# A change to a kernel

A Trainium2 kernel in Tile for eight cores. Each change is traced through the code before it is run; then its result is given, and at the end why.

## The inputs

From the reference program:

~~~python
D_MODEL = 1024
BATCH = 1
SEQ = 2048
DEPTH = 1
N_Q_HEADS = 16
N_KV_HEADS = 2
HEAD_DIM = 64
Q_GROUP = N_Q_HEADS // N_KV_HEADS
ATTN_WIDTH = N_Q_HEADS * HEAD_DIM
KV_WIDTH = N_KV_HEADS * HEAD_DIM
WINDOW = 128
BLOCK = 128
NEG_INF = -1e30
NUM_BUCKETS = 32
MAX_DISTANCE = 128
POOL_WINDOWS = (2, 4, 8, 16)
N_POOL_GROUPS = 4
POOL_WIDTH = D_MODEL
POOL_GROUP_WIDTH = POOL_WIDTH // N_POOL_GROUPS
DEEPNORM_ALPHA = (2 * DEPTH) ** 0.25
DEEPNORM_BETA = (8 * DEPTH) ** -0.25
LN_EPS = 1e-5
SPLITS = (ATTN_WIDTH, KV_WIDTH, KV_WIDTH, ATTN_WIDTH, POOL_WIDTH, POOL_WIDTH, D_MODEL, D_MODEL)
IN_WIDTH = sum(SPLITS)
kernel_name = "hybrid_swa_sink_pool_deepnorm_adaln"
_drawn_inputs = setup_float32
def setup_float32(seed: int = 0) -> dict:
    key = jax.random.key(0)
    ks = jax.random.split(key, 16)
    f32 = jnp.float32
    n = lambda k, shape: jax.random.normal(k, shape, f32)
    return {
        "x": n(ks[0], (BATCH, SEQ, D_MODEL)),
        "c": n(ks[1], (BATCH, D_MODEL)),
        "rel_bias": 0.5 * n(ks[2], (NUM_BUCKETS, N_Q_HEADS)),
        "w_ada": 0.1 * D_MODEL ** -0.5 * n(ks[3], (DEPTH, D_MODEL, 3 * D_MODEL)),
        "b_ada": 0.01 * n(ks[4], (DEPTH, 3 * D_MODEL)),
        "w_in": D_MODEL ** -0.5 * n(ks[5], (DEPTH, D_MODEL, IN_WIDTH)),
        "sinks": n(ks[6], (DEPTH, N_Q_HEADS)),
        "w_pool_mix": POOL_GROUP_WIDTH ** -0.5 * n(ks[7], (DEPTH, N_POOL_GROUPS, POOL_GROUP_WIDTH, POOL_GROUP_WIDTH)),
        "pool_scale": 1.0 + 0.1 * n(ks[8], (DEPTH, POOL_WIDTH)),
        "w_attn_proj": DEEPNORM_BETA * ATTN_WIDTH ** -0.5 * n(ks[9], (DEPTH, ATTN_WIDTH, D_MODEL)),
        "w_pool_proj": DEEPNORM_BETA * POOL_WIDTH ** -0.5 * n(ks[10], (DEPTH, POOL_WIDTH, D_MODEL)),
        "w_out": DEEPNORM_BETA * D_MODEL ** -0.5 * n(ks[11], (DEPTH, D_MODEL, D_MODEL)),
        "ln_gain": 1.0 + 0.02 * n(ks[12], (DEPTH, D_MODEL)),
        "ln_bias": 0.02 * n(ks[13], (DEPTH, D_MODEL)),
    }
def setup_float32(seed=0):
    import zlib
    import numpy as np
    out = dict(_drawn_inputs(seed))
    spreads = {}
    factors = {'c': 4.439,
     'rel_bias': 8.0,
     'w_ada': 4.447,
     'b_ada': 8.0,
     'sinks': 8.0,
     'pool_scale': 7.063,
     'w_attn_proj': 3.191,
     'ln_gain': 2.89,
     'ln_bias': 2.747}
    for name, (base, spread) in spreads.items():
        noise = np.random.default_rng([zlib.crc32(name.encode()), seed]).standard_normal(out[name].shape)
        drawn = base * np.exp(spread * noise) if base else spread * noise
        out[name] = __import__('jax').numpy.asarray(drawn.astype(out[name].dtype))
    for name, factor in factors.items():
        out[name] = (out[name] * factor).astype(out[name].dtype)
    return out
def setup_inputs():
    return {k: jnp.asarray(v).astype(jnp.bfloat16) for k, v in setup_float32(0).items()}
~~~

## The kernel

This version passes the check below.

~~~python
import math
import ml_dtypes
import numpy as np
from concourse import bass, mybir
from concourse.libnrt import (
    PhysicalAddress,
    get_dma_mask_from_physical,
    logical_to_physical_core_id,
)
F32 = mybir.dt.float32
BF16 = mybir.dt.bfloat16
U16 = mybir.dt.uint16
ACT = mybir.ActivationFunctionType
ALU = mybir.AluOpType
D = 1024
KC = 8
H = 16
ALPHA = 2.0 ** 0.25
EPS = 1e-5
BIG = 1e30
NWIN = 11
NPOOL = 5
PIECES = ((0, 64), (64, 64), (128, 64), (192, 32), (224, 32))
NP = len(PIECES)
class InOrder:
    def __init__(self, tc, engine):
        self._tc = tc
        self._engine = engine
    def __getattr__(self, name):
        call = getattr(self._engine, name)
        def issue(*args, **kwargs):
            return self._tc.keep_in_program_order(call(*args, **kwargs))
        return issue
WINDOWS = (2, 4, 8, 16)
AXES = ("core_a", "core_b", "hbm")
def input_shard_spec():
    return {
        "w_ada": (None, None, AXES),
        "b_ada": (None, AXES),
    }
def _bucket(dist):
    d = np.maximum(dist, 1).astype(np.float32)
    large = 16 + (np.log(d / np.float32(16)) / np.float32(math.log(128 / 16)) * np.float32(16)).astype(np.int32)
    large = np.minimum(large, 31)
    return np.where(dist < 16, dist, large)
def _constants():
    m = np.arange(256)
    onehot = -(np.arange(32)[:, None] == _bucket(m % 128)[None, :]).astype(np.float32)
    shifted = [np.concatenate([np.roll(onehot, a, axis=1), np.tile(np.arange(4) == a, (32, 1))], axis=1) for a in range(4)]
    onehot = np.concatenate(shifted, axis=0)
    i = np.arange(128)
    upper = (i[None, :] > i[:, None]).astype(np.float32)
    consts = np.zeros((128, 128 * 4), np.float32)
    half = 0.5 * (i[:, None] % 64 == i[None, :] % 64)
    quart = 0.25 * (i[:, None] % 32 == i[None, :] % 32)
    pairs = np.concatenate([half / 512, quart], axis=1).astype(np.float32)
    consts[:, 0:128] = np.eye(128)
    consts[:, 128:256] = upper
    consts[:, 256:384] = upper.T
    consts[:, 384:512] = 1.0 - upper.T
    perpid = np.zeros((8, 66), np.float32)
    for p in range(8):
        for g, w in enumerate(WINDOWS):
            t = np.arange(16)
            perpid[p, g * 16:(g + 1) * 16] = w / np.minimum(t + 1, w) if p == 0 else 1.0
        perpid[p, 64] = 0.0 if p == 0 else 1.0
        perpid[p, 65] = BIG if p == 0 else 0.0
    return (
        onehot.astype(ml_dtypes.bfloat16),
        consts.astype(ml_dtypes.bfloat16),
        upper.astype(np.uint16),
        perpid,
        pairs,
    )
def kernel(tc, ins, outs):
    nc = tc.nc
    pe, act, dve, pool, sp = (InOrder(tc, e) for e in (nc.tensor, nc.scalar, nc.vector, nc.gpsimd, nc.sync))
    out = outs[0]
    x, c, rel_bias = ins["x"], ins["c"], ins["rel_bias"]
    w_in = ins["w_in"][0]
    onehot_np, consts_np, upper_np, perpid_np, pairs_np = _constants()
    onehot_d = nc.inline_tensor(onehot_np, name="k_onehot")
    consts_d = nc.inline_tensor(consts_np, name="k_consts")
    upper_d = nc.inline_tensor(upper_np, name="k_upper")
    perpid_d = nc.inline_tensor(perpid_np, name="k_perpid")
    pairs_d = nc.inline_tensor(pairs_np, name="k_pairs")
    import contextlib
    es = contextlib.ExitStack()
    with es:
        sb = es.enter_context(tc.sbuf_pool(name="sb", bufs=1))
        ps = es.enter_context(tc.psum_pool(name="ps", bufs=1))
        def T(shape, dt, name, **kw):
            return sb.tile(shape, dt, name=name, **kw)
        PO = tc.keep_in_program_order
        idle = T([128, 512], BF16, "idle")
        nc.vector.memset(idle[:], 0.0)
        def keep_warm(n):
            wp = ps.tile([128, 512], F32, name="warm_ps", tag="pt", bufs=1)
            for i in range(n):
                pe.matmul(wp[:], idle[:, 0:128], idle[:], start=(i == 0), stop=(i == n - 1))
        warm = T([1, 1], F32, "warm")
        nc.vector.memset(warm[:], 0.0)
        act.activation(warm[:], warm[:], ACT.Tanh)
        c_sb = T([128, 8], BF16, "c_sb")
        nc.sync.dma_start(c_sb[:], c[0, :].rearrange("(p j) -> p j", j=8))
        wada = T([128, 8, 384], BF16, "wada", tag="tm")
        wada_v = ins["w_ada"][0].rearrange("(p j) n -> p j n", j=8)
        for i in range(2):
            nc.sync.dma_start(wada[:, 4 * i:4 * i + 4, :], wada_v[:, 4 * i:4 * i + 4, :])
        rb4 = T([128, H], BF16, "rb4")
        act.dma_start(rb4[:], rel_bias[:, :].unsqueeze(0).to_broadcast([4, 32, H]))
        onehot = T([128, 260], BF16, "onehot")
        act.dma_start(onehot[:], onehot_d[:, :])
        bada = T([128, 3], BF16, "bada")
        with nc.allow_non_contiguous_dma(reason="small vector"):
            act.dma_start(bada[:], ins["b_ada"][0, :].rearrange("(f p) -> p f", p=128))
        ident_t = T([128, 128], BF16, "ident")
        act.dma_start(ident_t[:], consts_d[:, 0:128])
        ident = ident_t[:]
        masks = T([128, 3, 128], BF16, "masks")
        mgt = masks[:, 0, :]
        mTp = masks[:, 1, :]
        mTc = masks[:, 2, :]
        pid = nc.sync.partition_id()
        xt = T([128, 3, D], BF16, "xt")
        x0 = x[0]
        sp.dma_start(xt[:, 1:3, :], x0[bass.ds(pid * 256, 256), :].rearrange("(t p) d -> p t d", p=128))
        w_kv = T([128, 8, 256], BF16, "w_kv")
        perpid = T([128, 66], F32, "perpid")
        upper = T([128, 128], U16, "upper")
        sinks = T([128, H], BF16, "sinks")
        flag = perpid[:, 64:65]
        negflag = perpid[:, 65:66]
        def wtile(name):
            return sb.tile([128, 8, 512], BF16, name=name, tag="win", bufs=NWIN)
        class W:
            def __init__(self, name, src):
                v = src.rearrange("(k p) n -> p k n", p=128)
                self.v = v
                self.name = name
                self.h = []
            def load(self, i, pieces=1, t=None):
                t = wtile(self.name) if t is None else t
                self.h.append(t)
                n = 512 // pieces
                for q in range(pieces):
                    PO(nc.sync.dma_start(t[:, :, q * n:(q + 1) * n], self.v[:, :, i * 512 + q * n:i * 512 + (q + 1) * n]))
            def col(self, k, c0, n=128):
                return self.h[c0 // 512][:, k, c0 % 512:c0 % 512 + n]
        w_q = W("w_q", w_in[:, 0:1024])
        wq0 = wtile("w_q")
        w_q.h.append(wq0)
        sp.dma_start(wq0[:, :, 0:256], w_q.v[:, :, 0:256])
        th_c = T([128, 8], F32, "th_c")
        silc = T([128, 8], F32, "silc")
        silb = T([128, 8], BF16, "silb")
        act.activation(th_c[:], c_sb[:], ACT.Tanh, scale=0.5)
        dve.scalar_tensor_tensor(silc[:], th_c[:], 1.0, c_sb[:], ALU.add, ALU.mult)
        dve.tensor_scalar(silb[:], silc[:], 0.5, None, ALU.mult)
        negb1 = T([128, H, 128], BF16, "negb1")
        rbd = T([128, 4, H], BF16, "rbd")
        dve.tensor_tensor(rbd[:], rb4[:].unsqueeze(1).to_broadcast([128, 4, H]), onehot[:, 256:260].unsqueeze(2).to_broadcast([128, 4, H]), ALU.mult)
        def bias_block(jb):
            bp = ps.tile([128, 32, H], F32, name="bias_ps", tag="ssgg"[jb], bufs=2 + jb // 2)
            for jj in range(0, 32, 4):
                j = jb * 32 + jj
                pe.matmul(bp[:, jj:jj + 4, :], onehot[:, 128 - j:256 - j], rbd[:], start=True, stop=True)
            src = bp[:].rearrange("p j h -> p h j")
            dst = negb1[:, :, jb * 32:(jb + 1) * 32]
            if jb < 2:
                act.copy(dst, src)
            else:
                dve.tensor_copy(dst, src)
        keep_warm(10)
        bias_block(0)
        mod_ps = ps.tile([128, 3], F32, name="mod_ps", tag="g", bufs=3)
        for f in range(3):
            for j in range(8):
                pe.matmul(mod_ps[:, f:f + 1], wada[:, j, f * 128:(f + 1) * 128], silb[:, j:j + 1], start=(j == 0), stop=(j == 7))
        mine = T([128, 3], F32, "mine")
        dve.tensor_tensor(mine[:], mod_ps[:], bada[:], ALU.add)
        every = T([128, 8, 3], F32, "every")
        w_ag = W("w_ag", w_in[:, 1280:2304])
        w_pin = W("w_pin", w_in[:, 2304:3328])
        w_pg = W("w_pg", w_in[:, 3328:4352])
        w_ma = W("w_ma", w_in[:, 4352:5376])
        w_mp = W("w_mp", w_in[:, 5376:6400])
        w_ap = W("w_ap", ins["w_attn_proj"][0])
        w_pp = W("w_pp", ins["w_pool_proj"][0])
        w_out = W("w_out", ins["w_out"][0])
        h_out = T([128, 3, 128], BF16, "h_out")
        hr = T([128, 3, 128], BF16, "hr")
        first = contextlib.ExitStack()
        cc = first.enter_context(tc.collective(replica_groups=[list(range(8))], shared_outs=[every[:], hr[:]], sems=2))
        recv, recv_halo = cc.sems
        cc.remote_dma_broadcast_einops(every[:], mine[:], remote_sem=recv, repeat="R p f -> S p R f")
        PO(nc.gpsimd.tensor_copy(wq0[:, 0, 256:257], mine[:, 0:1]))
        cc.wait_inc(recv, 16, acquire=[every[:]])
        def send_halo():
            for arm in tc.SwitchCoreId([mybir.EngineType.Pool], n=128):
                rank = arm.logical % 8
                base = arm.logical - rank
                phys = [logical_to_physical_core_id(base + r, arm.node_id_4) for r in range(8)]
                nxt = phys[(rank + 1) % 8]
                pa = PhysicalAddress.from_phys(nxt, node_id=arm.node_id_4)
                masks_ = [get_dma_mask_from_physical(phys[r], phys[(r + 1) % 8]) for r in range(8)]
                width = min(bin(m).count("1") for m in masks_)
                lanes = [b for b in range(16) if masks_[rank] >> b & 1]
                lanes = lanes[::len(lanes) // width][:width]
                cc.remote_dma(
                    hr[:], h_out[:], remote_sem=recv_halo, pid=pa.pnc, routing_id=pa.rid,
                    dma_engine_mask=sum(1 << b for b in lanes),
                )
                cc.wait_inc(recv_halo, width, acquire=[hr[:]])
        sp.dma_start(wq0[:, :, 256:512], w_q.v[:, :, 256:512])
        sp.dma_start(w_kv[:], w_in[:, 1024:1280].rearrange("(k p) n -> p k n", p=128))
        PO(nc.sync.dma_start(perpid[:], perpid_d[bass.ds(pid, 1), :].to_broadcast([128, 66])))
        sp.dma_start(sinks[:], ins["sinks"][0:1, :].to_broadcast([128, H]))
        sp.dma_start(upper[:], upper_d[:, :])
        sp.dma_start(masks[:], consts_d[:, 128:512].rearrange("p (a b) -> p a b", a=3))
        w_q.load(1, 2)
        w_ag.load(0)
        ev = every[:].rearrange("p r f -> p (r f)")
        gcol = T([128, 8], BF16, "gcol")
        gbc = T([128, D], BF16, "gbc")
        gate_row = tc.dram_tile([1, D], BF16, name="gate_row")
        pool.tensor_scalar(gcol[:], ev[:, 16:24], 1.0, 0.5 / ALPHA, ALU.add, ALU.mult)
        with nc.allow_non_contiguous_dma(reason="small vector"):
            pool.dma_start(gate_row[0, :].rearrange("(k p) -> p k", p=128), gcol[:])
        negsink = T([128, H], F32, "negsink")
        for jb in range(1, 4):
            bias_block(jb)
        groups = (((0, 1), "s", 2), ((2, 3), "s", 2), ((4,), "pt", 1), ((5, 6, 7), "g", 3))
        xt_of = {}
        for ks, tag, bufs in groups:
            g_ = ps.tile([128, len(ks), 256], BF16, name="xT_ps", tag=tag, bufs=bufs)
            for n, k in enumerate(ks):
                xt_of[k] = g_[:, n, :]
                for t in range(2):
                    pe.transpose(g_[:, n, t * 128:(t + 1) * 128], xt[:, 1 + t, k * 128:(k + 1) * 128], ident)
        kA = T([128, 256], BF16, "kA")
        kB = T([128, 256], BF16, "kB")
        kBh = T([128, 128], BF16, "kBh")
        vv = T([128, 2, 128], BF16, "vv")
        scol = T([128, 8], F32, "scol")
        dve.tensor_scalar(scol[:], ev[:, 8:16], 1.0, None, ALU.add)
        uT = T([128, KC, 384], BF16, "uT")
        korder = (2, 0, 3, 1, 5, 6, 4, 7)
        for k in (0, 1, 4):
            act.activation(uT[:, k, 128:384], xt_of[k], ACT.Identity, bias=ev[:, k:k + 1], scale=scol[:, k:k + 1])
        for k in (2, 3, 5, 6, 7):
            dve.tensor_scalar(uT[:, k, 128:384], xt_of[k], scol[:, k:k + 1], ev[:, k:k + 1], ALU.mult, ALU.add)
        def keys_values():
            k_ps = ps.tile([128, 256], F32, name="k_ps", tag="g", bufs=3)
            for k in range(KC):
                pe.matmul(k_ps[:], w_kv[:, k, 0:128], uT[:, k, 128:384], start=(k == 0), stop=(k == 7))
            act.copy(h_out[:, 0, :], k_ps[:, 128:256])
            dve.tensor_copy(kA[:], k_ps[:])
            dve.tensor_copy(h_out[:, 2, :].rearrange("p (k t) -> p k t", k=8), uT[:, :, 368:384])
            dve.tensor_scalar(negsink[:], sinks[:], -1.0, None, ALU.mult)
            dve.tensor_copy(kB[64:128, :], kA[0:64, :])
            dve.tensor_copy(kB[0:64, :], kA[64:128, :])
            v_ps = ps.tile([128, 2, 128], F32, name="v_ps", tag="g", bufs=3)
            for t in (1, 0):
                for k in range(KC):
                    pe.matmul(v_ps[:, t, :], uT[:, k, 128 + t * 128:256 + t * 128], w_kv[:, k, 128:256], start=(k == 0), stop=(k == 7))
            act.mul(h_out[:, 1, :], v_ps[:, 1, :], 0.5)
            act.mul(vv[:], v_ps[:], 0.5)
            send_halo()
        def halo():
            pool.tensor_copy(kBh[64:128, :], hr[0:64, 0, :])
            pool.tensor_copy(kBh[0:64, :], hr[64:128, 0, :])
            pool.tensor_copy(uT[:, :, 112:128], hr[:, 2, :].rearrange("p (k t) -> p k t", k=8))
        negb0 = T([128, H, 128], BF16, "negb0", tag="negb0")
        mfl = T([128, 128], BF16, "mfl")
        pool.tensor_scalar(mfl[:], mgt, negflag, None, ALU.mult)
        pool.tensor_tensor(negb0[:, 0:8, :], negb1[:, 0:8, :], mfl[:].unsqueeze(1).to_broadcast([128, 8, 128]), ALU.add)
        qT = T([128, 8, 256], BF16, "qT", tag="qy")
        sga = T([128, 8, 256], BF16, "sga")
        sgp = T([128, 8, 256], BF16, "sgp")
        tm = T([128, 8, 2, 256], F32, "tm")
        pin = T([128, 8, 272], BF16, "pin")
        pooled = T([128, 8, 256], BF16, "pooled")
        gaT = T([128, 8, 256], BF16, "gaT")
        gpT = T([128, 8, 256], BF16, "gpT")
        pscale = T([128, 8], F32, "pscale")
        def dense_mm(wt, cp):
            pt = ps.tile([128, 2, 256], F32, name="dense_ps", tag="g", bufs=3)
            for a in range(2):
                for k in korder:
                    pe.matmul(pt[:, a, :], wt.col(k, cp * 256 + a * 128), uT[:, k, 128:384], start=(k == korder[0]), stop=(k == korder[-1]))
            return pt
        def u_q(cp):
            pt = dense_mm(w_q, cp)
            def evac():
                act.mul(qT[:, 2 * cp:2 * cp + 2, :], pt[:], -0.125)
            return evac
        def u_gate(wl, dst, cp):
            pt = dense_mm(wl, cp)
            def evac():
                tg = sb.tile([128, 2, 256], F32, name="tg", tag="tg", bufs=2)
                act.activation(tg[:], pt[:], ACT.Tanh, scale=0.5)
                return lambda: dve.scalar_tensor_tensor(dst[:, 2 * cp:2 * cp + 2, :], tg[:], 1.0, pt[:], ALU.add, ALU.mult)
            return evac
        def u_m(wl, which, cp):
            pt = dense_mm(wl, cp)
            def evac():
                act.activation(tm[:, 2 * cp:2 * cp + 2, which, :], pt[:], ACT.Tanh, scale=0.5)
            return evac
        def u_pin(gi):
            pts = []
            wpin = sb.tile([128, 2, 256], BF16, name="wpin", tag="wpin", bufs=2)
            for ch in (2 * gi, 2 * gi + 1):
                pt = ps.tile([128, 272], F32, name="pin_ps", tag="g", bufs=3)
                for k in range(KC):
                    pe.matmul(pt[:], w_pin.col(k, ch * 128), uT[:, k, 112:384], start=(k == 0), stop=(k == 7))
                pts.append(pt)
                act.copy(pin[:, ch, :], pt[:])
                act.mul(wpin[:, ch % 2, :], pt[:, 16:272], float(WINDOWS[gi]))
            def evac():
                two = pin[:, 2 * gi:2 * gi + 2, :]
                pool.tensor_scalar(two[:, :, 0:16], two[:, :, 0:16], flag, None, ALU.mult)
                w = 1
                lo = 0
                src = two
                while w < WINDOWS[gi]:
                    nxt = sb.tile([128, 2, 272], F32, name="ptree", tag="ptree", bufs=2)
                    pool.tensor_tensor(nxt[:, :, lo + w:272], src[:, :, lo + w:272], src[:, :, lo:272 - w], ALU.add)
                    lo += w
                    w *= 2
                    src = nxt
                corr = perpid[:, gi * 16:(gi + 1) * 16].unsqueeze(1).to_broadcast([128, 2, 16])
                pool.tensor_tensor(src[:, :, 16:32], src[:, :, 16:32], corr, ALU.mult)
                pool.tensor_tensor(pooled[:, 2 * gi:2 * gi + 2, :], src[:, :, 16:272], wpin[:], ALU.subtract)
            return evac
        def mix(gi):
            pt = ps.tile([128, 2, 256], F32, name="mix_ps", tag="g", bufs=3)
            for a in range(2):
                for b in range(2):
                    pe.matmul(pt[:, a, :], wmix[:, gi, b, a * 128:(a + 1) * 128], pooled[:, 2 * gi + b, :], start=(b == 0), stop=(b == 1))
            def post():
                for a in range(2):
                    oc = 2 * gi + a
                    dve.scalar_tensor_tensor(gpT[:, oc, :], pt[:, a, :], pscale[:, oc:oc + 1], sgp[:, oc, :], ALU.mult, ALU.mult)
            return post
        st_ = {}
        def A(b, g, half):
            if half == 0:
                st_[(b, g)] = (
                    sb.tile([128, 8], F32, name="negm", tag="negm", bufs=3),
                    sb.tile([128, 8], F32, name="rsum", tag="rsum", bufs=3),
                    sb.tile([128, 8], F32, name="ske", tag="ske", bufs=3),
                    sb.tile([128, 8, 128], BF16, name="P", tag="P", bufs=3),
                )
            negm, rsum, ske, P = st_[(b, g)]
            negb = negb0 if b == 0 else negb1
            sp_ = ps.tile([128, 2, 2, 256], F32, name="s_ps", tag="s", bufs=2)
            for pr in range(2):
                for e in range(2):
                    hp = slice(e * 64, (e + 1) * 64)
                    q_ = qT[hp, g * 4 + half * 2 + pr, b * 128:(b + 1) * 128]
                    own = kA if e == g else kB
                    if b:
                        pe.matmul(sp_[:, e, pr, :], q_, own[hp, :], start=True, stop=True)
                    else:
                        prev = hr[hp, 0, :] if e == g else kBh[hp, :]
                        pe.matmul(sp_[:, e, pr, 0:128], q_, prev, start=True, stop=True)
                        pe.matmul(sp_[:, e, pr, 128:256], q_, own[hp, 0:128], start=True, stop=True)
            def post():
                dve.copy_predicated(sp_[:, :, :, 128:256], upper[:].unsqueeze(1).unsqueeze(1).to_broadcast([128, 2, 2, 128]), sp_[:, :, :, 0:128])
                nS = sb.tile([128, 4, 128], F32, name="nS", tag="nS", bufs=2)
                for a in range(4):
                    hl = half * 4 + a
                    h = g * 8 + hl
                    dve.tensor_tensor_reduce(out=nS[:, a, :], in0=sp_[:, a % 2, a // 2, 128:256], in1=negb[:, h, :], scale=1.0, scalar=negsink[:, h:h + 1], op0=ALU.add, op1=ALU.min, accum_out=negm[:, hl:hl + 1])
                    act.activation(P[:, hl, :], nS[:, a, :], ACT.Exp, bias=negm[:, hl:hl + 1], scale=-1.0, accum_out=rsum[:, hl:hl + 1])
                if half:
                    sk = sb.tile([128, 8], F32, name="sk", tag="sk", bufs=2)
                    dve.tensor_tensor(sk[:], negm[:], negsink[:, g * 8:(g + 1) * 8], ALU.subtract)
                    act.activation(ske[:], sk[:], ACT.Exp)
            return post
        def N(b, g):
            negm, rsum, ske, P = st_[(b, g)]
            def post():
                den = sb.tile([128, 8], F32, name="den", tag="den", bufs=2)
                dve.tensor_tensor(den[:], rsum[:], ske[:], ALU.add)
                rden = sb.tile([128, 8], F32, name="rden", tag="rden", bufs=2)
                dve.reciprocal(rden[:], den[:])
                for hl in range(8):
                    dve.tensor_scalar(P[:, hl, :], P[:, hl, :], rden[:, hl:hl + 1], None, ALU.mult)
            return post
        PT_t = {}
        def TR(b, g):
            P = st_[(b, g)][3]
            pt = ps.tile([128, 8, 128], BF16, name="pt_ps", tag="pt", bufs=1)
            for hl in range(8):
                pe.transpose(pt[:, hl, :], P[:, hl, :], ident)
            def post():
                PTp = sb.tile([128, 8, 128], BF16, name="PTp", tag="PTp", bufs=2)
                PTc = sb.tile([128, 8, 128], BF16, name="PTc", tag="PTc", bufs=2)
                dve.tensor_tensor(PTp[:], pt[:], mTp.unsqueeze(1).to_broadcast([128, 8, 128]), ALU.mult)
                dve.tensor_tensor(PTc[:], pt[:], mTc.unsqueeze(1).to_broadcast([128, 8, 128]), ALU.mult)
                PT_t[(b, g)] = (PTp, PTc)
            return post
        def V(b, g):
            PTp, PTc = PT_t[(b, g)]
            av = ps.tile([128, 4, 128], F32, name="av_ps", tag="g", bufs=3)
            gs = slice(g * 64, (g + 1) * 64)
            vp = vv[:, 0, gs] if b else hr[:, 1, gs]
            for n, (v_, PT) in enumerate(((vp, PTp), (vv[:, b, gs], PTc))):
                for e in range(2):
                    pe.matmul(av[e * 64:(e + 1) * 64, :, :], v_, PT[:, e::2, :], start=(n == 0), stop=(n == 1))
            return lambda: dve.tensor_tensor(gaT[:, g * 4:(g + 1) * 4, b * 128:(b + 1) * 128], av[:], sga[:, g * 4:(g + 1) * 4, b * 128:(b + 1) * 128], ALU.mult)
        def w_out_scale(k):
            dve.tensor_tensor(w_out.h[1][:, k, :], w_out.h[1][:, k, :], gbc[:, 512:1024], ALU.mult)
        def pool_scale_cols():
            for gi in range(4):
                pool.tensor_scalar(pscale[:, 2 * gi:2 * gi + 2], pscale_b[:, 2 * gi:2 * gi + 2], 0.5 / WINDOWS[gi], None, ALU.mult)
        ag = lambda i: u_gate(w_ag, sga, i)
        pg = lambda i: u_gate(w_pg, sgp, i)
        ma = lambda i: u_m(w_ma, 0, i)
        mp = lambda i: u_m(w_mp, 1, i)
        plan = [
            (lambda: u_q(2), [lambda: A(1, 0, 0)]),
            (lambda: u_q(3), [lambda: A(1, 0, 1)]),
            (lambda: ag(0), [lambda: A(0, 0, 0)]),
            (lambda: ag(1), [lambda: N(1, 0)]),
            (lambda: ag(2), [lambda: A(0, 0, 1)]),
            (lambda: ag(3), [lambda: A(1, 1, 0)]),
            (lambda: u_pin(0), [lambda: N(0, 0)]),
            (lambda: u_pin(1), [lambda: A(1, 1, 1)]),
            (lambda: u_pin(2), [lambda: TR(1, 0)]),
            (lambda: u_pin(3), [lambda: A(0, 1, 0)]),
            (lambda: pg(0), [lambda: V(1, 0), lambda: N(1, 1)]),
            (lambda: pg(1), [lambda: A(0, 1, 1)]),
            (lambda: pg(2), [lambda: TR(0, 0)]),
            (lambda: pg(3), [lambda: V(0, 0), lambda: N(0, 1)]),
            (lambda: ma(0), [lambda: TR(1, 1)]),
            (lambda: ma(1), [lambda: V(1, 1)]),
            (lambda: ma(2), [lambda: TR(0, 1)]),
            (lambda: ma(3), [lambda: V(0, 1)]),
            (lambda: mp(0), []),
            (lambda: mp(1), [lambda: mix(0)]),
            (lambda: mp(2), [lambda: mix(1)]),
            (lambda: mp(3), [lambda: mix(2)]),
        ]
        q_ps = [ps.tile([128, 256], F32, name="q_ps", tag="g", bufs=3) for a in range(2)]
        for k in korder:
            for a in range(2):
                pe.matmul(q_ps[a][:], w_q.col(k, a * 128), uT[:, k, 128:384], start=(k == korder[0]), stop=(k == korder[-1]))
        for a in range(2):
            act.mul(qT[:, a, :], q_ps[a][:], -0.125)
        q1 = u_q(1)
        q1()
        keys_values()
        ag1 = wtile("w_ag")
        pool.tensor_copy(ag1[:, 0, 0:1], mine[:, 0:1])
        pool.dma_start(gbc[:], gate_row[0:1, :].to_broadcast([128, D]))
        pool.tensor_tensor(negb0[:, 8:16, :], negb1[:, 8:16, :], mfl[:].unsqueeze(1).to_broadcast([128, 8, 128]), ALU.add)
        w_ag.load(1, t=ag1)
        w_pin.load(0)
        w_pin.load(1)
        wmix = T([128, 4, 2, 256], BF16, "wmix")
        sp.dma_start(wmix[:], ins["w_pool_mix"][0].rearrange("g (a p) n -> p g a n", p=128))
        pscale_b = T([128, 8], BF16, "pscale_b")
        with nc.allow_non_contiguous_dma(reason="small vector"):
            sp.dma_start(pscale_b[:], ins["pool_scale"][0, :].rearrange("(k p) -> p k", p=128))
        for wt in (w_pg, w_ma, w_mp):
            wt.load(0)
            wt.load(1)
        for i in range(2):
            w_ap.load(i)
            w_pp.load(i)
        w_out.load(0)
        w_out.load(1)
        gain = T([128, 512], BF16, "gain")
        lnb = T([128, 512], BF16, "lnb")
        for hf in range(2):
            hs = slice(hf * 512, (hf + 1) * 512)
            sp.dma_start(gain[hf * 64:(hf + 1) * 64, :], ins["ln_gain"][0:1, hs].to_broadcast([64, 512]))
            sp.dma_start(lnb[hf * 64:(hf + 1) * 64, :], ins["ln_bias"][0:1, hs].to_broadcast([64, 512]))
        gain4 = T([128, 256], BF16, "gain4")
        lnb4 = T([128, 256], BF16, "lnb4")
        for hf in range(4):
            hs = slice(hf * 256, (hf + 1) * 256)
            sp.dma_start(gain4[hf * 32:(hf + 1) * 32, :], ins["ln_gain"][0:1, hs].to_broadcast([32, 256]))
            sp.dma_start(lnb4[hf * 32:(hf + 1) * 32, :], ins["ln_bias"][0:1, hs].to_broadcast([32, 256]))
        pairs = T([128, 2, 128], F32, "pairs")
        sp.dma_start(pairs[:], pairs_d[:, :].rearrange("p (a b) -> p a b", a=2))
        pending = None
        for unit, extra in plan:
            late = pending() if pending is not None else None
            posts = [e() for e in extra]
            pending = unit()
            for p in posts:
                p()
            if late is not None:
                late()
            if unit is plan[0][0]:
                halo()
            if unit is plan[8][0]:
                pool_scale_cols()
        first.close()
        one_t = T([128, 1], F32, "one_t")
        dve.memset(one_t[:], 1.0)
        for k in range(KC):
            pool.tensor_tensor(w_out.h[0][:, k, :], w_out.h[0][:, k, :], gbc[:, 0:512], ALU.mult)
        for k in range(NPOOL):
            pool.tensor_tensor(w_out.h[1][:, k, :], w_out.h[1][:, k, :], gbc[:, 512:1024], ALU.mult)
        mix3 = mix(3)
        pending()
        mix3()
        warm2 = T([128, 1], F32, "warm2")
        act.activation(warm2[:], tm[:, 7, 1, 255:256], ACT.Sqrt, bias=one_t[:], scale=0.0)
        yT = T([128, 8, 256], BF16, "yT", tag="qy")
        xz = T([128, 3, 512], BF16, "xz", tag="negb0")
        for q in range(3):
            for hf in range(2):
                sp.dma_start(xz[hf * 64:(hf + 1) * 64, q, :], x0[bass.ds(pid * 256 + q * 64, 64), hf * 512:(hf + 1) * 512])
        rcv = []
        for q, (t0, n) in enumerate(PIECES):
            r_t = sb.tile([128, 8, 8 * n], BF16, name="rcv", tag="win", bufs=NWIN)
            rcv.append(r_t)
        group = [list(range(8))]
        def proj(t0, n, dcs, after={}, between={}, before={}):
            ts = slice(t0, t0 + n)
            for dc in dcs:
                pp = ps.tile([128, 2, n], F32, name="proj_ps", tag="g", bufs=3)
                for w, (wt, src) in enumerate(((w_ap, gaT), (w_pp, gpT))):
                    for k in range(KC):
                        pe.matmul(pp[:, w, :], wt.col(k, dc * 128), src[:, k, ts], start=(k == 0), stop=(k == 7))
                    if w == 0:
                        for step in between.get(dc, ()):
                            step()
                for step in before.get(dc, ()):
                    step()
                y2 = sb.tile([128, 2, n], F32, name="y2", tag="y2", bufs=3)
                dve.scalar_tensor_tensor(y2[:], tm[:, dc, :, ts], 1.0, pp[:], ALU.add, ALU.mult)
                adder = pool if t0 else dve
                adder.tensor_tensor(yT[:, dc, ts], y2[:, 0, :], y2[:, 1, :], ALU.add)
                if t0 == 0 and dc >= NPOOL:
                    w_out_scale(dc)
                for step in after.get(dc, ()):
                    step()
        def z_mm(qs, residual):
            zps = {q: ps.tile([128, 8 * PIECES[q][1]], F32, name="z_ps", tag="s", bufs=2) for q in qs}
            k0 = -1 if residual else 0
            order = [(k, q) for q in qs for k in range(k0, 6)] + [(k, q) for q in qs for k in (6, 7)]
            for k, q in order:
                t0, n = PIECES[q]
                w = 8 * n
                t, r0 = t0 // 128, t0 % 128
                for hf in range(128 // n):
                    if k < 0:
                        lhs, rhs = ident[:, r0:r0 + n], xt[:, 1 + t, hf * w:(hf + 1) * w]
                    else:
                        lhs, rhs = yT[:, k, t0:t0 + n], w_out.col(k, hf * w, w)
                    pe.matmul(zps[q][hf * n:(hf + 1) * n, :], lhs, rhs, start=(k == k0), stop=(k == 7))
            return [zps[q] for q in qs]
        def quarter_stats(zp):
            me = sb.tile([128, 2], F32, name="me", tag="me", bufs=2)
            sq = sb.tile([128, 256], BF16, name="sq", tag="nS", bufs=2)
            act.activation(sq[:], zp[:], ACT.Square, scale=1.0 / 16, accum_out=me[:, 1:2])
            zz = sb.tile([128, 256], BF16, name="zz", tag="zz", bufs=2)
            dve.tensor_tensor_reduce(out=zz[:], in0=zp[:], in1=idle[:, 0:256], scale=1.0 / 256, scalar=0.0, op0=ALU.add, op1=ALU.add, accum_out=me[:, 0:1])
            return me
        def join(me, n, which, tag, bufs):
            tp = ps.tile([128, n], F32, name="stat_ps", tag=tag, bufs=bufs)
            pe.matmul(tp[:], pairs[:, which, :], me, start=True, stop=True)
            return tp
        def mean_square(tp):
            m2 = sb.tile([128, 1], F32, name="m2", tag="m2", bufs=2)
            dve.tensor_scalar(m2[:], tp[:, 0:1], tp[:, 0:1], tp[:, 1:2], ALU.mult, ALU.min)
            return m2
        def root(tp, m2):
            var = sb.tile([128, 1], F32, name="var", tag="var", bufs=2)
            dve.scalar_tensor_tensor(var[:], tp[:, 1:2], EPS / (ALPHA * ALPHA), m2[:], ALU.add, ALU.subtract)
            std = sb.tile([128, 1], F32, name="std", tag="std", bufs=2)
            act.activation(std[:], var[:], ACT.Sqrt)
            return std
        def deviation(tp):
            return root(tp, mean_square(tp))
        def inverse(std):
            rstd = sb.tile([128, 1], F32, name="rstd", tag="rstd", bufs=2)
            dve.reciprocal(rstd[:], std[:])
            return rstd
        def normalize(q, zp, mean, rstd):
            w = 8 * PIECES[q][1]
            shift = sb.tile([128, 1], F32, name="shift", tag="shift", bufs=2)
            dve.tensor_scalar(shift[:], mean, rstd, -1.0, ALU.mult, ALU.mult)
            xh = sb.tile([128, w], BF16, name="xh", tag="tg", bufs=2)
            act.activation(xh[:], zp[:], ACT.Identity, bias=shift[:], scale=rstd)
            return xh
        def affine_gain(xh):
            dve.tensor_tensor(xh[:], xh[:], gain[:], ALU.mult)
        def affine_bias(q, xh):
            dve.tensor_tensor(rcv[q][:, 0, :], xh[:], lnb[:], ALU.add)
            send(q)
        RUNS = (1, 2, 2, 2, 2)
        first_sem = [sum(RUNS[:q]) for q in range(NP + 1)]
        def runs(q):
            w = 128 // RUNS[q]
            return [(tcc.sems[first_sem[q] + i], slice(i * w, (i + 1) * w)) for i in range(RUNS[q])]
        def send(q):
            dst = rcv[q]
            for arm in tc.SwitchCoreId([mybir.EngineType.Pool], n=128):
                rank = arm.logical % 8
                base = arm.logical - rank
                phys = [logical_to_physical_core_id(base + r, arm.node_id_4) for r in range(8)]
                if rank == 0:
                    total = sum(bin(get_dma_mask_from_physical(phys[r], phys[0])).count("1") for r in range(1, 8))
                    for sem, rows in runs(q):
                        tcc.wait_inc(sem, total, acquire=[dst[rows]])
                else:
                    mask = get_dma_mask_from_physical(phys[rank], phys[0])
                    pa = PhysicalAddress.from_phys(phys[0], node_id=arm.node_id_4)
                    for sem, rows in runs(q):
                        tcc.remote_dma(
                            dst[rows, rank, :], dst[rows, 0, :], remote_sem=sem, pid=pa.pnc, routing_id=pa.rid,
                            dma_engine_mask=mask, local_sem=done,
                        )
                    if q == NP - 1:
                        tcc.wait_inc(done, first_sem[NP] * bin(mask).count("1"), acquire_for_writing=[r[:, 0, :] for r in rcv], block_collective=True)
        def store(q):
            t0, n = PIECES[q]
            parts = 128 // n
            ov = out[0].rearrange("(r t) (h d) -> h t r d", r=8, h=parts)[:, t0:t0 + n]
            for hf in range(parts):
                sp.dma_start(ov[hf], rcv[q][hf * n:(hf + 1) * n])
        with tc.collective(replica_groups=group, shared_outs=[r[:] for r in rcv], sems=first_sem[NP] + 1) as tcc:
            done = tcc.sems[first_sem[NP]]
            tcc.wait_entry_barrier(synchronizes=[r[:] for r in rcv])
            def piece(q):
                (zp,) = z_mm([q], False)
                me = sb.tile([128, 2], F32, name="me", tag="me", bufs=2)
                zs = sb.tile([128, 512], F32, name="zs", tag="ptree", bufs=2)
                dve.tensor_tensor_reduce(out=zs[:], in0=zp[:], in1=xz[:, q, :], scale=1.0, scalar=0.0, op0=ALU.add, op1=ALU.add, accum_out=me[:, 0:1])
                sq = sb.tile([128, 512], BF16, name="sq", tag="nS", bufs=2)
                act.activation(sq[:], zs[:], ACT.Square, accum_out=me[:, 1:2])
                v = {}
                def joined():
                    v["tp"] = join(me[:], 2, 0, "pt", 1)
                def dev():
                    v["std"] = deviation(v["tp"])
                def norm():
                    v["xh"] = normalize(q, zs, v["tp"][:, 0:1], inverse(v["std"])[:])
                def fin_gain():
                    affine_gain(v["xh"])
                def fin_bias():
                    affine_bias(q, v["xh"])
                return joined, dev, norm, fin_gain, fin_bias
            proj(0, 128, range(8))
            proj(128, 64, range(0, 2))
            p0 = piece(0)
            proj(128, 64, range(2, 5))
            p0[0]()
            p0[1]()
            p0[2]()
            p1 = piece(1)
            proj(128, 64, range(5, 6))
            p0[3]()
            p0[4]()
            proj(128, 64, range(6, 8))
            proj(192, 64, range(0, 1), {0: [p1[2]]}, {0: [p1[0], p1[1]]})
            p1[3]()
            p2 = piece(2)
            p1[4]()
            proj(192, 64, range(1, 8), {4: [p2[2]], 7: [p2[3], p2[4]]}, {}, {3: [p2[0], p2[1]]})
            (z3,) = z_mm([3], True)
            me3 = quarter_stats(z3)
            (z4,) = z_mm([4], True)
            me4 = quarter_stats(z4)
            tp3 = join(me3[:], 2, 1, "g", 3)
            tp4 = join(me4[:], 2, 1, "g", 3)
            std3 = deviation(tp3)
            o1 = sb.tile([128, 256], F32, name="o1", tag="o1")
            dve.scalar_tensor_tensor(o1[:], z3[:], tp3[:, 0:1], gain4[:], ALU.subtract, ALU.mult)
            negm4 = sb.tile([128, 1], F32, name="negm4", tag="shift", bufs=2)
            act.mul(negm4[:], tp4[:, 0:1], -1.0)
            xc4 = sb.tile([128, 256], BF16, name="xc4", tag="tg", bufs=2)
            act.activation(xc4[:], z4[:], ACT.Identity, bias=negm4[:])
            m24 = mean_square(tp4)
            rstd3 = inverse(std3)
            std4 = root(tp4, m24)
            dve.scalar_tensor_tensor(rcv[3][:, 0, :], o1[:], rstd3[:], lnb4[:], ALU.mult, ALU.add)
            pool.tensor_tensor(xc4[:], xc4[:], gain4[:], ALU.mult)
            send(3)
            dve.scalar_tensor_tensor(rcv[4][:, 0, :], xc4[:], inverse(std4)[:], lnb4[:], ALU.mult, ALU.add)
            send(4)
            with tc.If(pid == 0):
                for q in range(NP):
                    store(q)
~~~

## The check

Each version is built for the chip and then run in the instruction-level simulator with its race detector on. The run must end, and the outputs must be finite and agree with the reference within bounds. A version can fail by a data race, a semaphore race, a deadlock, NaN or inf, wrong values, a read of memory that it has not written, or a refusal by the build. The simulator fills memory that was never written with NaN and refuses most reads of bytes that still belong to an earlier tile. Tile gives a tile its slot at its first write; tiles of one tag take their slots in the order in which the code first writes them, while other ready work may be reordered; a deadlock over slots is found when the kernel is built. The race detector takes semaphore waits and drains, with what follows from them, as order. Queue order serves between TensorE's matmuls and transposes, except in the row-tile case below; on another engine it does not order a compute instruction's write after an earlier compute instruction's read, whatever the distance. It also counts as data races, when nothing orders them, two engines on one PSUM bank and 32-partition quadrant, reads included; two matmuls from different row tiles of one tiling mode into one bank and quadrant; and two Pool instructions in which different Q7 cores both read or both write the same 16 partitions, the cores being counted from each operand's start partition. A wait on an engine's compute instruction covers its earlier compute instructions. Most reads of SBUF or PSUM bytes last written under another tensor's name are refused, padding included.

## Change 1, to the kernel above

~~~diff
--- before.py
+++ after.py
@@ -309,19 +309,20 @@
             return evac
         def u_pin(gi):
             pts = []
+            first_ = 16 - WINDOWS[gi]
             wpin = sb.tile([128, 2, 256], BF16, name="wpin", tag="wpin", bufs=2)
             for ch in (2 * gi, 2 * gi + 1):
                 pt = ps.tile([128, 272], F32, name="pin_ps", tag="g", bufs=3)
                 for k in range(KC):
-                    pe.matmul(pt[:], w_pin.col(k, ch * 128), uT[:, k, 112:384], start=(k == 0), stop=(k == 7))
+                    pe.matmul(pt[:, first_:272], w_pin.col(k, ch * 128), uT[:, k, 112 + first_:384], start=(k == 0), stop=(k == 7))
                 pts.append(pt)
-                act.copy(pin[:, ch, :], pt[:])
+                act.copy(pin[:, ch, first_:272], pt[:, first_:272])
                 act.mul(wpin[:, ch % 2, :], pt[:, 16:272], float(WINDOWS[gi]))
             def evac():
                 two = pin[:, 2 * gi:2 * gi + 2, :]
-                pool.tensor_scalar(two[:, :, 0:16], two[:, :, 0:16], flag, None, ALU.mult)
+                pool.tensor_scalar(two[:, :, first_:16], two[:, :, first_:16], flag, None, ALU.mult)
                 w = 1
-                lo = 0
+                lo = first_
                 src = two
                 while w < WINDOWS[gi]:
                     nxt = sb.tile([128, 2, 272], F32, name="ptree", tag="ptree", bufs=2)
@@ -558,11 +559,11 @@
                     pe.matmul(zps[q][hf * n:(hf + 1) * n, :], lhs, rhs, start=(k == k0), stop=(k == 7))
             return [zps[q] for q in qs]
         def quarter_stats(zp):
-            me = sb.tile([128, 2], F32, name="me", tag="me", bufs=2)
+            me = sb.tile([128, 2, 16], F32, name="me4", tag="me4", bufs=2)
             sq = sb.tile([128, 256], BF16, name="sq", tag="nS", bufs=2)
-            act.activation(sq[:], zp[:], ACT.Square, scale=1.0 / 16, accum_out=me[:, 1:2])
+            act.activation(sq[:], zp[:], ACT.Square, scale=1.0 / 16, accum_out=me[:, 1, 0:1])
             zz = sb.tile([128, 256], BF16, name="zz", tag="zz", bufs=2)
-            dve.tensor_tensor_reduce(out=zz[:], in0=zp[:], in1=idle[:, 0:256], scale=1.0 / 256, scalar=0.0, op0=ALU.add, op1=ALU.add, accum_out=me[:, 0:1])
+            dve.tensor_tensor_reduce(out=zz[:], in0=zp[:], in1=idle[:, 0:256], scale=1.0 / 256, scalar=0.0, op0=ALU.add, op1=ALU.add, accum_out=me[:, 0, 0:1])
             return me
         def join(me, n, which, tag, bufs):
             tp = ps.tile([128, n], F32, name="stat_ps", tag=tag, bufs=bufs)
@@ -670,8 +671,8 @@
             me3 = quarter_stats(z3)
             (z4,) = z_mm([4], True)
             me4 = quarter_stats(z4)
-            tp3 = join(me3[:], 2, 1, "g", 3)
-            tp4 = join(me4[:], 2, 1, "g", 3)
+            tp3 = join(me3[:, :, 0], 2, 1, "g", 3)
+            tp4 = join(me4[:, :, 0], 2, 1, "g", 3)
             std3 = deviation(tp3)
             o1 = sb.tile([128, 256], F32, name="o1", tag="o1")
             dve.scalar_tensor_tensor(o1[:], z3[:], tp3[:, 0:1], gain4[:], ALU.subtract, ALU.mult)
@@ -683,7 +684,7 @@
             rstd3 = inverse(std3)
             std4 = root(tp4, m24)
             dve.scalar_tensor_tensor(rcv[3][:, 0, :], o1[:], rstd3[:], lnb4[:], ALU.mult, ALU.add)
-            pool.tensor_tensor(xc4[:], xc4[:], gain4[:], ALU.mult)
+            dve.tensor_tensor(xc4[:], xc4[:], gain4[:], ALU.mult)
             send(3)
             dve.scalar_tensor_tensor(rcv[4][:, 0, :], xc4[:], inverse(std4)[:], lnb4[:], ALU.mult, ALU.add)
             send(4)
~~~

### Trace

1. Hunks in order.
   - `u_pin`: adds `first_ = 16 - WINDOWS[gi]`; narrows the `pin_ps` matmul output (tag "g"), the `uT` slice, the `pin` copy and the flag multiply, and starts `lo` at `first_`.
   - `quarter_stats`: `me` becomes `[128, 2, 16]` F32 under a new tag `me4`, bufs 2. The accumulators go to `me[:, 1, 0:1]` and `me[:, 0, 0:1]`.
   - `join` calls: the moving operand becomes `me3[:, :, 0]` and `me4[:, :, 0]`.
   - Tail: the `xc4` by `gain4` multiply moves from Pool to Vector.

2. Widths in `u_pin`. `WINDOWS` is (2, 4, 8, 16), so `first_` is 14, 12, 8, 0. For gi=0 the output `pt[:, 14:272]` has 258 columns and `uT[:, k, 126:384]` has 258. For gi=1 both have 260, for gi=2 both 264, for gi=3 both 272. The PSUM start for gi=0 is byte 56 and the end is byte 1088, inside one 2048-byte bank. The bf16 start at column 126 of `uT` is a multiple of two bytes. Shapes and alignment agree.

3. Does anything read `pt` or `pin` below `first_`? `act.copy(pin[:, ch, first_:272], pt[:, first_:272])` reads only what the matmuls wrote. `act.mul(wpin..., pt[:, 16:272], ...)` starts at 16, above every `first_`. The flag multiply runs on `two[:, :, first_:16]`, which the copy wrote for both channels. The first tree step is the other reader of `pin`, and its lower bound is `lo`.

4. Tree for gi=0: w=1, lo=14 writes `nxt[15:272]` from `src[15:272]` and `src[14:271]`; then lo=15, w=2, and the loop ends. For gi=2: lo=8 writes 9:272; lo=9, w=2 writes 11:272 from 11:272 and 9:270; lo=11, w=4 writes 15:272 from 15:272 and 11:268; lo=15, w=8 ends. For gi=3: lo is 0, 1, 3, 7 and the last write is 15:272 from 15:272 and 7:264. Each step reads only from the lower bound that the step before wrote, so the recycled `ptree` slots give no stale bytes.

5. Are the sums the same? For gi=1, lo=12 writes 13:272, then lo=13, w=2 writes 15:272 from 15:272 and 13:270. Column 16 then holds pin columns 13 to 16, the four-wide window. On rank 0 the columns below 16 are multiplied by `flag` = 0, and `first_:16` covers all positions below 16 that the window of a column read later can reach, since column 16 reaches back to 17-W. `src[:, :, 16:32]` times `corr` and the subtraction of `wpin` read from 16 up, always written. Values stay the same.

6. Is the halo ordered before the narrower read? `halo()` writes `uT[:, :, 112:128]` after plan[0], and the first `u_pin` is plan[6]. The read from column 126 still overlaps that write, so Tile still sees the dependency. For gi=3 the slice is the original one. The order is kept.

7. Accumulation and banks. The eight matmuls per channel keep `start=(k == 0)` on one output range. The Trainium skill's PSUM page says that a first matmul clears the written bits of the whole bank and later ones add where the bit is set; columns 14 to 271 get their bit at k=0 and accumulate for k=1 to 7. Columns below are left alone and unread. Neither the slots of "g" nor the engine pairs change.

8. `me4` tile: who writes what the join reads? ScalarE writes element 16 (`me[:, 1, 0:1]`) and VectorE element 0. `me3[:, :, 0]` is [128, 2] with a step of 16 elements, reading elements 0 and 16 only. The other thirty stay unwritten and unread. The F32 moving operand with partition in dim 0 and one free step is an ordinary pattern; the output `tp` of [128, 2] is unchanged. Columns 0 and 1 of `tp` remain mean and mean square.

9. Slots of `me4`: two tiles, two bufs, so no wait for release can arise. Tag `me` keeps three users, the pieces, over two slots, with fewer claims than before. The `g` order of `z3`, `z4` ("s") and the two joins does not move.

10. Space: does 256 bytes fit? Slots padded to 32 bytes, per partition: win 90112, tm 16384, xt and uT 12288, negb0/negb1/qy/w_kv/wmix/pooled 24576, sga/sgp/gaT/gpT 16384, pin 4352, ptree 4352, tg 4096, nS 4096, P 6144, PTp and PTc 8192, wpin 2048, y2 3072, gbc 2048: 198144. Then idle 1024, onehot 544, ident, upper, mfl 768, masks 768, perpid 288, h_out and hr 1536, kA/kB/kBh/vv 1792, gain/lnb/gain4/lnb4 3072, pairs 1024, zz 1024, o1 1024: 12864, giving 211008.

11. Small ones: rbd 128, every 96, negsink 64, negm/rsum/ske 288, sk/den/rden 192, me 64, m2/var/std/rstd/shift 320, and fifteen 32-byte tiles 480: 1632. The old total is 212640. Adding 256 gives 212896 against 212992 (the skill's SBUF page: 224 KiB less 16 KiB). It fits with 96 bytes left, a thin margin.

12. Tail on Vector: is `dve.tensor_tensor(xc4, xc4, gain4)` legal and ordered? Both inputs and the output are SBUF bf16 from partition 0, so the two-quadrant hang of the Vector page does not arise. It overwrites its own input at the same addresses. Its writer is the ScalarE Identity, issued before `std4`; that needs only `z4` and `tp4`, so no cycle forms with the Vector queue, where m24, rstd3, var4 and the `rcv[3]` write come first. The next Vector read of `xc4` is a dependency that Tile covers with a wait.

13. What left Pool? Only a multiply between the halo-era work and `send(3)`. `send(3)` waits on `rcv[3]`, written by Vector, and `send(4)` on `rcv[4]`, written by Vector too; neither relied on the multiply being on Pool. Semaphore counts in `runs(q)` and `done` are untouched.

14. Weighing: no fault was found. The riskiest new access is the narrowed tree read at `lo = first_`, closed by the copy into `pin[:, ch, first_:272]` and by lo ending at 15 for every window. The remaining doubt is the 96-byte margin in SBUF. The forecast is that the version passes.

Verdict before the run: it passes the check (chance of passing: 86 in 100).

### Result

The version was refused by the build.

~~~text
ValueError: Not enough space for pool "sb" with 207.90625 kb per partition, max_allocated=0 in MemoryType.SB. There was 207.8740234375 kb per partition left
Pool allocated at kernel.py:110
~~~

## Why change 1 failed

Another version passed the same check. Against the failing version:

~~~diff
--- before.py
+++ after.py
@@ -122,9 +122,9 @@
         mTp = masks[:, 1, :]
         mTc = masks[:, 2, :]
         pid = nc.sync.partition_id()
-        xt = T([128, 3, D], BF16, "xt")
+        xt = T([128, 2, D], BF16, "xt")
         x0 = x[0]
-        sp.dma_start(xt[:, 1:3, :], x0[bass.ds(pid * 256, 256), :].rearrange("(t p) d -> p t d", p=128))
+        sp.dma_start(xt[:, 0:2, :], x0[bass.ds(pid * 256, 256), :].rearrange("(t p) d -> p t d", p=128))
         w_kv = T([128, 8, 256], BF16, "w_kv")
         perpid = T([128, 66], F32, "perpid")
         upper = T([128, 128], U16, "upper")
@@ -237,7 +237,7 @@
             for n, k in enumerate(ks):
                 xt_of[k] = g_[:, n, :]
                 for t in range(2):
-                    pe.transpose(g_[:, n, t * 128:(t + 1) * 128], xt[:, 1 + t, k * 128:(k + 1) * 128], ident)
+                    pe.transpose(g_[:, n, t * 128:(t + 1) * 128], xt[:, t, k * 128:(k + 1) * 128], ident)
         kA = T([128, 256], BF16, "kA")
         kB = T([128, 256], BF16, "kB")
         kBh = T([128, 128], BF16, "kBh")
@@ -553,7 +553,7 @@
                 t, r0 = t0 // 128, t0 % 128
                 for hf in range(128 // n):
                     if k < 0:
-                        lhs, rhs = ident[:, r0:r0 + n], xt[:, 1 + t, hf * w:(hf + 1) * w]
+                        lhs, rhs = ident[:, r0:r0 + n], xt[:, t, hf * w:(hf + 1) * w]
                     else:
                         lhs, rhs = yT[:, k, t0:t0 + n], w_out.col(k, hf * w, w)
                     pe.matmul(zps[q][hf * n:(hf + 1) * n, :], lhs, rhs, start=(k == k0), stop=(k == 7))
~~~

The message reports that pool "sb" needs 207.90625 KB per partition, 212896 bytes, where 207.8740234375 KB, 212863 bytes, is left. It is short by 33 bytes.

The growth is in `quarter_stats`: `me = sb.tile([128, 2, 16], F32, name="me4", tag="me4", bufs=2)`. One tile takes 2 × 16 × 4 = 128 bytes per partition, and two slots take 256. Tag `me` stays, because `piece` still claims it, so nothing comes back. The printed tiles came to 212640 bytes before the change, 223 under the space left; 256 more passes it. The `u_pin` edits keep every tile's shape, and the multiply moved to Vector allocates nothing.

The repair declares `xt` as `[128, 2, D]` in place of `[128, 3, D]`, which frees 1024 × 2 = 2048 bytes: 210848 needed, 2015 spare. Row 0 of the old `xt` was never written or read: the load filled `1:3` and both readers used `1 + t`. The load and those readers move down by one. This cures the shortage; it does not hide it. The rule, that the pool's slots must fit the space left, comes from the message; the sizes come from the code.

On a chip. The build refuses this version, so no program exists and nothing reaches a chip.

The trace in hindsight. Steps 10 and 11 did the sum and got it right: 212896 bytes is the message's figure to the byte. The false part is the limit in step 11, "212896 against 212992", with "It fits with 96 bytes left".

The SBUF page of the Trainium skill gives ≈208 KiB usable, an approximate figure. The step read it as exactly 212992 bytes. The builder had 212863, which is 129 bytes less; what takes those bytes is not printed. A margin of 96 bytes against a figure marked ≈ supports no claim of fit.

Step 14 named the margin as the remaining doubt, yet gave the tree read in `u_pin` as the riskiest access and forecast a pass. The printed code showed what to weigh: tag `me4` adds 256 bytes to a pool already within 352 bytes of even the rounded limit. The other steps hold against the printed code, and the message contradicts none of them.

To carry over. When a change adds a tag to a nearly full SBUF pool, count its bytes times `bufs`, check whether the old tag still has users, and treat the skill page's ≈208 KiB as approximate: here the builder left 129 bytes less, so a margin of 96 bytes was no margin.
